# A change to a kernel

A Trainium2 kernel in Tile. Each change is traced through the code before it is run; then its result is given, and at the end why.

## The inputs

From the reference program:

~~~python
D_MODEL = 1024
BATCH = 1
SEQ = 128
DEPTH = 1
DEC_BATCH = 1
DEC_SEQ = 512
PAST_LEN = 128
GRID_W = 64
NA_HEADS = 8
HEAD_DIM = 64
NA_WIDTH = NA_HEADS * HEAD_DIM
WIN_R = 8
WIN_C = 16
ROPE_BASE = 10000.0
DN_HEADS = 8
DN_DK = 64
DN_DV = 64
DN_QK_WIDTH = DN_HEADS * DN_DK
DN_V_WIDTH = DN_HEADS * DN_DV
DN_CONV_CH = 2 * DN_QK_WIDTH + DN_V_WIDTH
CONV_W = 5
CHUNK = 64
D_FF = 4 * D_MODEL
N_MOD = 6
EPS = 1e-6
NEG_INF = -1e30
IN_SIZES = (NA_WIDTH, NA_WIDTH, NA_WIDTH, DN_CONV_CH, 2 * DN_HEADS, 2 * DN_HEADS, DN_V_WIDTH, D_MODEL, D_MODEL)
IN_COLS = 3 * NA_WIDTH + DN_CONV_CH + 4 * DN_HEADS + DN_V_WIDTH + 2 * D_MODEL
kernel_name = 'neighbourhood_deltanet_flow_step'
_drawn_inputs = setup_inputs
def setup_inputs(seed: int = 0) -> dict:
    key = jax.random.key(seed)
    ks = jax.random.split(key, 24)
    f32 = jnp.float32
    def nrm(k, shape, s):
        return jax.random.normal(k, shape, f32) * s
    dt = jnp.exp(jax.random.uniform(ks[16], (DEPTH, 2, DN_HEADS), f32, math.log(1e-3), math.log(1e-1)))
    return {
        'x_prompt': nrm(ks[0], (BATCH, SEQ, D_MODEL), 1.0),
        'x_sample': nrm(ks[1], (DEC_BATCH, DEC_SEQ, D_MODEL), 1.0),
        'c': nrm(ks[2], (DEC_BATCH, D_MODEL), 1.0),
        'cache_na_k': nrm(ks[3], (DEC_BATCH, DEPTH, NA_HEADS, PAST_LEN, HEAD_DIM), 1.0),
        'cache_na_v': nrm(ks[4], (DEC_BATCH, DEPTH, NA_HEADS, PAST_LEN, HEAD_DIM), 1.0),
        'state_delta': nrm(ks[5], (DEC_BATCH, DEPTH, 2, DN_HEADS, DN_DK, DN_DV), DN_DK ** -0.5),
        'c_ctx': nrm(ks[6], (D_MODEL,), 1.0),
        'w_ada': nrm(ks[7], (DEPTH, D_MODEL, N_MOD * D_MODEL), 0.5 * D_MODEL ** -0.5),
        'b_ada': nrm(ks[8], (DEPTH, N_MOD * D_MODEL), 0.02),
        'norm_pre1': 1.0 + nrm(ks[9], (DEPTH, D_MODEL), 0.05),
        'norm_post1': 1.0 + nrm(ks[10], (DEPTH, D_MODEL), 0.05),
        'norm_pre2': 1.0 + nrm(ks[11], (DEPTH, D_MODEL), 0.05),
        'norm_post2': 1.0 + nrm(ks[12], (DEPTH, D_MODEL), 0.05),
        'w_in': nrm(ks[13], (DEPTH, D_MODEL, IN_COLS), D_MODEL ** -0.5),
        'conv_w': nrm(ks[14], (DEPTH, CONV_W, DN_CONV_CH), CONV_W ** -0.5),
        'a_log': jnp.log(jax.random.uniform(ks[15], (DEPTH, 2, DN_HEADS), f32, 1.0, 16.0)),
        'dt_bias': dt + jnp.log(-jnp.expm1(-dt)),
        'dn_norm': 1.0 + nrm(ks[17], (DEPTH, DN_DV), 0.05),
        'na_rpb': nrm(ks[18], (DEPTH, NA_HEADS, 2 * WIN_R - 1, 2 * WIN_C - 1), 0.02),
        'w_ao': nrm(ks[19], (DEPTH, NA_WIDTH, D_MODEL), NA_WIDTH ** -0.5),
        'w_do': nrm(ks[20], (DEPTH, DN_V_WIDTH, D_MODEL), DN_V_WIDTH ** -0.5),
        'w_out': nrm(ks[21], (DEPTH, D_MODEL, D_MODEL), D_MODEL ** -0.5),
        'w_ff1': nrm(ks[22], (DEPTH, D_MODEL, D_FF), D_MODEL ** -0.5),
        'w_ff2': nrm(ks[23], (DEPTH, D_FF, D_MODEL), D_FF ** -0.5),
    }
def setup_inputs(seed=0):
    import zlib
    import numpy as np
    out = dict(_drawn_inputs(seed))
    spreads = {}
    factors = {'norm_post1': 3.523,
     'norm_pre2': 3.638,
     'norm_post2': 4.072,
     'dn_norm': 3.936,
     'na_rpb': 200.0,
     'cache_na_k': 2.699}
    for name, (base, spread) in spreads.items():
        noise = np.random.default_rng([zlib.crc32(name.encode()), seed]).standard_normal(out[name].shape)
        drawn = base * np.exp(spread * noise) if base else spread * noise
        out[name] = __import__('jax').numpy.asarray(drawn.astype(out[name].dtype))
    for name, factor in factors.items():
        out[name] = (out[name] * factor).astype(out[name].dtype)
    return out
~~~

## The kernel

This version passes the check below. Parts that the changes do not touch are left out, as marked.

~~~python
from contextlib import ExitStack
import numpy as np
import concourse.bass as bass
import concourse.tile as tile
from concourse import mybir
from concourse._compat import with_exitstack
F32 = mybir.dt.float32
F32R = mybir.dt.float32r
BF16 = mybir.dt.bfloat16
I32 = mybir.dt.int32
AF = mybir.ActivationFunctionType
ALU = mybir.AluOpType
AX = mybir.AxisListType
PSUM = bass.MemoryType.PSUM
P = 128
D = 1024
KT = 8
T = 640
HP = 4
EPS = 1e-6
# ... lines 21 to 27 stand in the diff
    p = np.arange(128)
    loc = p % 64
    same = (p[:, None] // 64) == (p[None, :] // 64)
    f64 = np.arange(64)
# ... lines 32 to 56 left out
    for i, parts in enumerate(packs):
        off = 0
        out = []
        for n, a in parts:
            a = np.asarray(a, np.float32)
            _CW[n] = (i, off, a.shape[1])
            off += a.shape[1]
            out.append(a)
        res.append(np.ascontiguousarray(np.concatenate(out, 1)))
# ... lines 66 to 82 left out
def body(ctx: ExitStack, tc: tile.TileContext, I, O, dbg=None):
    nc = tc.nc
    dbg = dbg or {}
    V, S, G, PE = nc.vector, nc.scalar, nc.gpsimd, nc.tensor
# ... lines 87 to 89 left out
    cpool = ctx.enter_context(tc.tile_pool(name="cpool", bufs=1))
    wpool = ctx.enter_context(tc.tile_pool(name="wpool", bufs=4))
    pp = ctx.enter_context(tc.tile_pool(name="pp", bufs=2, space=PSUM))
    def ps_mm():
        return pp.tile([P, 512], F32, tag="mm", name="ps_mm", bufs=2)
# ... lines 95 to 105 left out
    nc.scalar.dma_start(cst[0], I["consts0"])
# ... lines 107 to 114 left out
        V.tensor_scalar(i, x.bitcast(I32), 1, None, op0=ALU.logical_shift_right)
# ... lines 116 to 128 left out
        raw = pool[0].tile([P, 1024], F32, tag=tag, name="raw", bufs=pool[1])
# ... lines 130 to 132 left out
    def split(raw, kt, n, pool=None, eng=V):
        pool = pool or wpool
        hi = pool.tile([P, 1024], F32R, tag="whi", name="whi")
        lo = pool.tile([P, 1024], F32R, tag="wlo", name="wlo")
        S.copy(hi, raw)
        eng.tensor_tensor(lo, raw, hi.bitcast(F32), op=ALU.subtract)
        return [x.rearrange("p (k n) -> p k n", k=kt) for x in (hi, lo)]
    def load_w(src, kt, n, pool=None, eng=V):
        return split(load_raw(src), kt, n, pool, eng)
# ... lines 142 to 148 left out
    def mm3(out, pairs):
        n = len(pairs)
        for i, (ah, al, bh, bl) in enumerate(pairs):
# ... lines 152 to 157 left out
    mod1 = cpool.tile([P, 2, 8, 2], F32, tag="mod1", name="mod1")
    mod2 = cpool.tile([P, 2, 8, 2], F32, tag="mod2", name="mod2")
    g_d = tc.dram_tile([2, 2, D], F32, name="g_d")
    with tc.tile_pool(name="small0", bufs=1) as sp0:
        c2 = sp0.tile([P, 16], F32, tag="c2", name="c2")
        nc.scalar.dma_start(c2, I["c2"])
        nc.scalar.dma_start(b_ada, I["b_ada_c"])
        nc.scalar.dma_start(npre, I["norm_pre_c"])
        th0 = sp0.tile([P, 16], F32, tag="th0", name="th0")
        S.activation(th0, c2, AF.Tanh, scale=0.5)
        V.memset(csl, 0.0)
        V.scalar_tensor_tensor(th0, th0, 1.0, c2, op0=ALU.add, op1=ALU.mult)
        V.tensor_scalar(csl[:, :, 0:2], th0.rearrange("p (k r) -> p k r", r=2), 0.5, None, op0=ALU.mult)
    def ada_rows(c, pool):
        raws = [load_raw(I["w_ada"][c, :, i * 1024 : i * 1024 + 1024], tag=t).rearrange("p (k n) -> p k n", k=4)
                for i, t in enumerate(("whi", "wlo") if pool is gp else ("raw", "raw"))]
        ps = ps_mm()
        for k in range(KT):
            g = k % 4
            PE.matmul(ps[32 * g : 32 * g + 32, :256], csl[:, k, :], raws[k // 4][:, g, :],
                      start=(k < 4), stop=(k >= 4), tile_position=(0, 32 * g))
# ... lines 179 to 186 stand in the diff
        V.tensor_scalar(dst[:, 0, kk], pc[:, 0:2], b_ada[:, bcol + kk : bcol + kk + 1], None, op0=ALU.add)
# ... lines 188 to 195 stand in the diff
        for i, x in enumerate((gb, gn)):
            nc.sync.dma_start(x, I["gate_c"][which, j, i])
        V.tensor_tensor(gb, gb, pc[:2, :256], op=ALU.add)
        V.tensor_tensor(gb, gb, gn, op=ALU.mult)
        nc.sync.dma_start(g_d[which, :, j * 256 : j * 256 + 256], gb)
    def gate_bcast(which, pool):
        gB = pool.tile([P, 2, D], F32, tag="gB", name="gB", bufs=1)
        for r in range(2):
            nc.scalar.dma_start(gB[:, r], g_d[which, r : r + 1, :].to_broadcast([P, D]))
# ... lines 205 to 210 left out
    gp = gctx.enter_context(tc.tile_pool(name="gp", bufs=3, side="right", reuse_waits="tile"))
    rctx = ExitStack()
    tk = rctx.enter_context(tc.tile_pool(name="tk", bufs=1))
    ba = tk.tile([P, 5, 32], F32, tag="ba", name="ba")
    kqS = tk.tile([P, 2, HP, 644], F32, tag="kqS", name="kqS")
    kt = tk.tile([P, 5, 512], F32, tag="kt", name="kt")
    vt = tk.tile([P, 5, 512], F32, tag="vt", name="vt")
# ... lines 218 to 222 left out
    EgS = tk.tile([P, 10, 2, 4], F32, tag="EgS", name="EgS")
    SX = tk.tile([P, 10, 6, 8], F32, tag="SX", name="SX")
    rq2 = tk.tile([P, 10, 8], F32, tag="rq2", name="rq2")
    z_d = tc.dram_tile([P, 5, 512], F32, name="z_d")
    qk_d = tc.dram_tile([HP, 2, P, T], F32, name="qk_d")
# ... lines 228 to 235 left out
    with tc.tile_pool(name="xp", bufs=1, side="right") as xp:
        xh = [kqS.rearrange("p i a c -> p (i a c)")[:, i * 2560 : i * 2560 + 2560].rearrange("p (t c) -> p t c", t=5)
              for i in range(2)]
        xTs = [y.rearrange("p t c -> p (t c)").rearrange("p (k c) -> p k c", k=4) for y in (vt, kt)]
        xT = [y[:, k] for y in xTs for k in range(4)]
        rawp[:] = [xp, 6]
        with tc.manual_schedule(engines={mybir.EngineType.SP}):
            for t in range(5):
                for i in range(2):
                    nc.sync.dma_start(xh[i][:, t], I["x"][t, :, i * 512 : i * 512 + 512])
            ss = xp.tile([P, 5, 2], F32, tag="ss", name="ss")
            for a, b in ((0, 2), (2, 4), (4, 5)):
                for t in range(a, b):
                    for i in range(2):
                        sq = xp.tile([P, 512], F32, tag="xsq", name="xsq", bufs=2)
                        S.activation(sq, xh[i][:, t], AF.Square, accum_out=ss[:, t, i : i + 1])
                ms = xp.tile([P, 2], F32, tag="ms", name="ms", bufs=2)[:, : b - a]
                V.tensor_tensor(ms, ss[:, a:b, 0], ss[:, a:b, 1], op=ALU.add)
                V.tensor_scalar(ms, ms, 1.0 / D, EPS, op0=ALU.mult, op1=ALU.add)
                rr = newton_rsqrt(xp, ms, b - a, f"rr{a}")
# ... lines 256 to 264 left out
            AHEAD = 2
            for kk in range(KT + AHEAD):
                if kk in (1, 5):
# ... lines 268 to 274 stand in the diff
                if k % 2 == 0:
                    zh, zl = split(zw[k // 2], 2, 512, eng=G)
                hf = xp.tile([P, T], F32, tag="sq", name="hf", bufs=3)
                for r, sl in ((0, slice(0, 128)), (1, slice(128, 640))):
                    S.activation(hhi[:, k, sl], xT[k][:, sl], AF.Identity,
                                 scale=mod1[:, 1, k, r : r + 1], bias=mod1[:, 0, k, r : r + 1])
                    V.tensor_scalar(hf[:, sl], xT[k][:, sl], mod1[:, 1, k, r : r + 1], mod1[:, 0, k, r : r + 1],
# ... lines 282 to 289 left out
            nc.sync.dma_start(cst[1], I["consts1"])
            nc.sync.dma_start(dnw, I["dn_norm_b"])
            nc.sync.dma_start(ab[:, 0:32], I["a_dt"])
            nc.sync.dma_start(cw, I["conv_c"])
# ... lines 294 to 303 left out
    behind.append(lastd[0])
    for t in range(5):
# ... lines 306 to 308 left out
        S.activation(zt, ps, AF.Tanh, scale=0.5)
        V.scalar_tensor_tensor(zz, zt, 1.0, ps, op0=ALU.add, op1=ALU.mult)
        G.tensor_tensor(zz, zz, dnw, op=ALU.mult)
        nc.scalar.dma_start(z_d[:, t], zz)
    wba = cv.tile([P, KT, 32], F32, tag="wba", name="wba")
    with tc.issue_after(lastd[0]):
        nc.sync.dma_start(wba, I["w_ba"])
    baT = cv.tile([P, T], F32, tag="baT", name="baT")
    for half in range(2):
        a, w = HALVES[half]
        ps = ps_mm()
        for k2 in range(2):
            for i, y in enumerate((hhi, hlo)):
# ... lines 322 to 337 left out
    V.tensor_scalar(t1, t1, 1.0, None, op0=ALU.add)
# ... lines 339 to 341 left out
    S.activation(t2, t2, AF.Exp, scale=-1.0)
    V.tensor_scalar(t3, t2, 2.0, None, op0=ALU.add)
    V.reciprocal(t3, t3)
    V.tensor_tensor(t2, t2, t3, op=ALU.mult)
    V.tensor_tensor(t3, t2, t2, op=ALU.mult)
# ... lines 347 to 349 left out
        V.tensor_tensor(po, po, t3, op=ALU.mult)
        V.tensor_scalar(po, po, 2.0 / n, None, op0=ALU.add)
    V.tensor_tensor(po, po, t2, op=ALU.mult)
    V.scalar_tensor_tensor(po, t1, 0.0, po, op0=ALU.max, op1=ALU.add)
# ... lines 354 to 356 left out
    V.tensor_tensor(glo, gg, ghi.bitcast(F32), op=ALU.subtract)
# ... lines 358 to 373 left out
    for hq in range(2):
        hs = slice(64 * hq, 64 * hq + 64)
# ... lines 376 to 392 left out
    o, _ = _CW["h0"][1:]
    halves2 = cst[1][:, o + 127 : o + 129]
    for x in range(3):
# ... lines 396 to 431 left out
        if x < 2:
# ... lines 433 to 435 left out
            if x == 0:
                for y in (SF, SB):
                    G.tensor_copy(y[:, :, 5], rs)
                continue
            bb = bp.rearrange("p t (e h) -> p e t h", e=2)
            for d in range(2):
                G.tensor_tensor(bb[:, d], beta[:, :, 8 * d : 8 * d + 8], rs, op=ALU.mult)
            G.tensor_copy(SB[:, :, 4], bb[:, 1])
            for d in range(2):
                G.tensor_tensor(bb[:, d], bb[:, d], rs, op=ALU.mult)
            G.tensor_tensor(SF[:, :, 4], s4.rearrange("p (t h) -> p t h", t=5), rs, op=ALU.mult)
            G.tensor_copy(SF[:, :, 0], bb[:, 0])
            G.tensor_tensor(SF[:, :, 1], bb[:, 0], E4[:, 1], op=ALU.mult)
            G.tensor_tensor(SB[:, :, 2], bb[:, 1], E4[:, 2], op=ALU.mult)
            for par in range(2):
                sl = slice(64 * par, 64 * par + 64)
                G.tensor_copy(SX[sl, par : par + 9 : 2], SF[sl])
                G.tensor_copy(SX[sl, 1 - par], SB[sl, 0])
                G.tensor_copy(SX[sl, 3 - par : 10 - par : 2][:, ::-1], SB[sl, 1:5])
            V.scalar_tensor_tensor(rq2, SX[:, :, 5], 4.0 / 64, SX[:, :, 5], op0=ALU.mult, op1=ALU.mult)
    cbx.close()
    cvx.close()
    dump("vt", vt)
    od_d = tc.dram_tile([HP, P, T], F32, name="od_d")
    o_d = tc.dram_tile([5, P, 512], F32, name="o_d")
    gt_d = tc.dram_tile([16, P, T], F32, name="gt_d")
    dctx = ExitStack()
    dpx = ExitStack()
    dp = dpx.enter_context(tc.tile_pool(name="dp", bufs=1, side="right", reuse_waits="tile"))
    dn = dctx.enter_context(tc.tile_pool(name="dn", bufs=1, reuse_waits="tile"))
    rawp[:] = [gp, 2]
    idb = dn.tile([P, 128], BF16, tag="idb", name="idb")
    V.tensor_copy(idb, ident)
    negb = dn.tile([P, 2, 64], BF16, tag="negb", name="negb")
    V.tensor_copy(negb[:, 0], C("neg_up"))
    V.tensor_copy(negb[:, 1], C("neg_lo"))
    YZb = [[dn.tile([P, 512], F32, tag=f"YZ{d}{i}", name=f"YZ{d}{i}") for i in range(2)] for d in range(2)]
# ... lines 473 to 475 left out
    def bch(ap):
        return ap.unsqueeze(2).to_broadcast([P, 8, 64])
    def bcm(name):
        return C(name).unsqueeze(1).to_broadcast([P, 8, 64])
    def h8(ap):
        return ap.rearrange("p (h d) -> p h d", h=8)
    def tmp(name):
        return dp.tile([P, 512], F32, tag="tmp", name=name, bufs=2)
    def transpose4(src, out, ps=None):
        ps = ps_tp() if ps is None else ps
        for hp in range(HP):
            PE.transpose(ps[:, hp * 128 : hp * 128 + 128], src[:, hp * 128 : hp * 128 + 128], ident)
        S.copy(out.rearrange("p a b -> p (a b)"), ps)
    def decay(m, d, mv, stat, lower):
        ps = ps_tb() if (m, d) == (0, 1) else ps_tp()
        for i, g in enumerate((ghi, glo)):
            W = dp.tile([P, 512], F32R, tag="W", name="W", bufs=2)
            G.tensor_tensor(h8(W), bcm(mv), bch(g.bitcast(F32)[:, m, d * 8 : d * 8 + 8]), op=ALU.mult)
            PE.matmul(ps, MR[stat], W, start=(i == 0), stop=False)
        PE.matmul(h8(ps), idb, negb[:, lower].unsqueeze(1).to_broadcast([P, 8, 64]), start=False, stop=True)
# ... lines 496 to 500 left out
    HS = [slice(0, 64), slice(64, 128)]
    def grams(m):
        res = [ps_tp().rearrange("p (i a d) -> p i a d", i=2, a=4) for hq in range(2)]
        for hp in range(HP):
            for par in range(2):
                a = TS[m] + 64 * par
                for hq, hs in enumerate(HS):
                    PE.matmul(res[hq][HS[par], :, hp], kqS[hs, 0, hp, a : a + 64], kqS[hs, :, hp, a : a + 64], start=True, stop=True)
        return res
    QD = [slice(32 * i, 32 * i + 32) for i in range(4)]
# ... lines 511 to 517 stand in the diff
            known = m in seen
            if not known:
                seen.add(m)
            Dm = decay(m, d, "mv_le" if d == 0 else "mv_lt", "m_gt" if d == 0 else "m_ge", 0)
# ... lines 522 to 527 stand in the diff
                if known:
                    nc.scalar.dma_start(gst.rearrange("p q i a d -> p (q i a d)"), gr_d[m - 1])
                    gr = [gst[:, hq] for hq in range(2)]
                else:
                    gr = grams(m)
                    if mf != mb:
                        for hq in range(2):
                            S.copy(gst[:, hq], gr[hq])
                        nc.scalar.dma_start(gr_d[m - 1], gst.rearrange("p q i a d -> p (q i a d)"))
            for hq in range(2):
                V.tensor_tensor(hq_view(U[:, d])[:, hq], gr[hq][:, 0], hq_view(DB)[:, hq], op=ALU.mult)
            kq = dn.tile([P, 512], F32, tag="KQD", name=f"KQD{d}", bufs=4)
# ... lines 540 to 545 stand in the diff
        for b in range(1, 4):
            V.scalar_tensor_tensor(Ud, U5[:, b], C("blk")[:, b : b + 1], Ud, op0=ALU.mult, op1=ALU.add)
        V.tensor_tensor(Ud, Ud, C("s16").unsqueeze(1).to_broadcast([P, 16, 16]), op=ALU.mult)
        Y = dp.tile([P, 16, 16], F32, tag="Yd", name="Yd")
        V.tensor_copy(Y, C("i16").unsqueeze(2).to_broadcast([P, 16, 16]))
        for q in range(15, 0, -1):
            w = 16 - q
            tq = dp.tile([P, 16, 16], F32, tag="tq", name="tq")
            V.stream_shuffle(tq[:, q:, :].rearrange("p c u -> p (c u)"), Y[:, q:, :].rearrange("p c u -> p (c u)"),
                             [q] * 16 + [16 + q] * 16)
            V.tensor_tensor(tq[:, q:, :], tq[:, q:, :], Ud[:, :, q].unsqueeze(1).to_broadcast([P, w, 16]), op=ALU.mult)
            V.tensor_tensor(Y[:, q:, :], Y[:, q:, :], tq[:, q:, :], op=ALU.subtract)
        Yp = dp.tile([P, 16, 32], F32, tag="Yp", name="Yp")
        Yx = Y.rearrange("p c u -> p u c")
        for b in range(2):
            V.tensor_scalar(Yp[:, :, 16 * b : 16 * b + 16], Yx, C("blk2")[:, b : b + 1], None, op0=ALU.mult)
# ... lines 562 to 567 stand in the diff
            for qd in range(4):
                c0 = h * 64 + 32 * (qd % 2)
                PE.matmul(pg_[QD[qd], u * 32 : u * 32 + 32], U[32 * qd : 32 * qd + 16, d, c0 : c0 + 32],
# ... lines 571 to 576 stand in the diff
                PE.matmul(pc_[QD[qd], u * 32 : u * 32 + 32], Gm[QD[qd], u], Yp[QD[qd], u], start=True, stop=True,
                          tile_position=(32 * qd, 32 * qd))
# ... lines 579 to 584 stand in the diff
            for par in range(2):
                r1, r2 = QD[2 * par], QD[2 * par + 1]
                PE.matmul(pg2[r2, u * 32 : u * 32 + 32], U[r1, d, h * 64 + 32 : h * 64 + 64], Zp[r1, u], start=True, stop=True,
                          tile_position=(64 * par, 64 * par + 32))
        Gm = dp.tile([P, 16, 32], F32, tag="Gm", name="Gm")
# ... lines 590 to 595 stand in the diff
                r1, r2 = QD[2 * par], QD[2 * par + 1]
                PE.matmul(pc2[r1, h * 32 : h * 32 + 32], Gm[r2, h], Yp[r2, h], start=True, stop=True,
                          tile_position=(64 * par + 32, 64 * par))
                PE.matmul(pc2[r2, h * 32 : h * 32 + 32], Yp[r2, 8 + h], Gm[r2, 8 + h], start=True, stop=True,
                          tile_position=(64 * par + 32, 64 * par + 32))
        YZ = [YZb[d][buf] for d in range(2)]
        for qd in range(4):
            c0 = 32 * (qd % 2)
            V.tensor_copy(h8(YZ[0])[QD[qd], :, c0 : c0 + 32], Yp[QD[qd], 0:8])
            S.copy(h8(YZ[1])[QD[qd], :, c0 : c0 + 32], Zp[QD[qd], 8:16])
        for par in range(2):
# ... lines 607 to 626 stand in the diff
                for hp in range(HP):
                    for d in range(2):
                        a = TS[m[d]] + ts[d].start
                        for hq, hs in enumerate(HS):
                            PE.matmul(ps[hq][ts[d], i, hp], kqS[hs, i, hp, a : a + 64], St[hs, d, hp], start=True, stop=True)
            kS = dn.tile([P, 512], F32, tag="kS", name="kS", bufs=1)
# ... lines 633 to 680 stand in the diff
        else:
            S.copy(ot, o1)
        if first:
# ... lines 684 to 693 stand in the diff
        V.tensor_tensor(s8, s8, rq2, op=ALU.mult)
        V.tensor_scalar(s8, s8, EPS, None, op0=ALU.add)
        rs = newton_rsqrt(dn, s8, 8, "fo")
        V.tensor_tensor(rs, rs, rq, op=ALU.mult)
        zt = dn.tile([P, 512], F32, tag="fzt", name="fzt")
        for sl, mm in hv:
# ... lines 700 to 705 stand in the diff
            a = TILES[mm][0]
            nc.scalar.dma_start(od_d[:, :, a + sl.start : a + sl.stop].rearrange("a p t -> p a t"), oT[:, :, sl])
    def fill_v(c):
        w = load_tok(I["w_v"][c], 256)
        cs = slice(c * 256, c * 256 + 256)
        for t in range(5):
            ps = ps_mm()
            mm3(ps[:, :256], tok_pairs(t, w))
            vv = gp.tile([P, 320], F32, tag="gth", name="vv")
            S.copy(vv[:, :256], ps[:, :256])
# ... lines 716 to 721 stand in the diff
        for half in range(2):
            ps = ps_mm()
            mm3(ps[:, :320], feat_pairs(whi, wlo, half))
            vv = gp.tile([P, 320], F32, tag="gth", name="qk")
            S.activation(vv, ps[:, :320], AF.Copy, scale=(-0.125 if mi == 0 else 1.0))
# ... lines 727 to 732 stand in the diff
            th = gp.tile([P, 320], F32, tag="gth", name="gth")
            ps = ps_mm()
# ... lines 735 to 783 stand in the diff
    rctx.close()
    lctx = ExitStack()
    mctx = ExitStack()
    mb = mctx.enter_context(tc.tile_pool(name="mb", bufs=1, reuse_waits="tile"))
    brh = [None, mb.tile([P, HP, T], F32R, tag="aoh", name="aoh")][::-1]
    brl = [None, mb.tile([P, HP, T], F32R, tag="aol", name="aol")][::-1]
    dop = mb.tile([P, KT, T], F32, tag="dop", name="dop")
# ... lines 791 to 793 left out
    with (
        tc.tile_pool(name="at0", bufs=2, side="right", reuse_waits="tile") as at0,
        tc.tile_pool(name="at", bufs=2, side="right", reuse_waits="tile") as at,
    ):
# ... lines 798 to 807 left out
        nc.scalar.dma_start(rope, I["rope"])
        ckT = at0.tile([P, HP, 128], F32, tag="ckT", name="ckT", bufs=1)
        nc.scalar.dma_start(ckT, I["ckT"])
        cvt = at0.tile([P, 512], F32, tag="cvt", name="cvt", bufs=1)
        nc.scalar.dma_start(cvt, I["cv"])
# ... lines 813 to 817 left out
        swap = [16 + i for i in range(16)] + list(range(16))
        bi, bth = [0, 1], [None, None]
        for hp in range(HP):
# ... lines 821 to 823 left out
            for mi in range(2):
# ... lines 825 to 829 left out
                if mi == 0:
                    qb = at0.tile([P, T], F32, tag="qb", name="qb")
                    S.copy(qb[:, 0:128], x[:, 0:128])
                    G.tensor_tensor(x[:, 128:640], x[:, 128:640], rope[:, 0:512], op=ALU.mult)
# ... lines 834 to 836 left out
                else:
                    G.tensor_tensor(x[:, 128:640], x[:, 128:640], rope[:, 0:512], op=ALU.mult)
# ... lines 839 to 841 left out
            for b in range(5):
# ... lines 843 to 845 left out
                sps = [ps_tp() for _ in range(2)]
                if b < 4:
                    for hs, ps in zip(hh, sps):
                        kg = kT[hs, 128:640].rearrange("p (r c) -> p r c", r=8)
                        lq = qb[hs, 128 + 128 * b : 256 + 128 * b]
                        PE.matmul(ps[:, 0:256].rearrange("p (r c) -> p r c", r=8), lq, kg[:, :, W0[b] : W0[b] + 32], start=True, stop=True)
                    for hs, ps in zip(hh, sps):
                        PE.matmul(ps[:, 256:384], qb[hs, 128 + 128 * b : 256 + 128 * b], ckT[hs, hp, :], start=True, stop=True)
                else:
                    for hs, ps in zip(hh, sps):
                        PE.matmul(ps[:, :128], qb[hs, 0:128], kT[hs, 0:128], start=True, stop=True)
                pTs = []
                for hq, ps in enumerate(sps):
                    h = 2 * hp + hq
                    st = at.tile([P, 8], F32, tag="st", name="st", bufs=4)
                    pr = at.tile([P, 384], F32, tag="pr", name="pr", bufs=3)
                    if b < 4:
                        if b != 2:
                            bt = bias[bi[hq]]
                            bi[hq] = (bi[hq] + 2) % 4
                            nc.scalar.dma_start(bt[:, 0:256], I["bias"][h, (0, 1, 1, 2)[b]])
                            G.tensor_scalar(bt[:, 0:256], bt[:, 0:256], -1.0, None, op0=ALU.mult)
                            bth[hq] = bt
                        s = at.tile([P, 384], F32, tag="s", name="s")
                        V.tensor_tensor_reduce(s, ps[:, 0:384], bth[hq], 1.0, 3.0e38, ALU.add, ALU.min, st[:, 0:1])
                    else:
                        V.tensor_reduce(st[:, 0:1], ps[:, :128], axis=AX.X, op=ALU.min)
                        s = ps[:, :128]
                    S.activation(pr[:, :nk], s, AF.Exp, bias=st[:, 0:1], scale=-1.0, accum_out=st[:, 1:2])
                    V.reciprocal(st[:, 2:3], st[:, 1:2])
                    V.tensor_scalar(pr[:, :nk], pr[:, :nk], st[:, 2:3], None, op0=ALU.mult)
                    pt = ps_st(hq)
                    for j in range(nj):
                        PE.transpose(pt[:, j * 128 : j * 128 + 128], pr[:, j * 128 : j * 128 + 128], ident)
                    pT = at.tile([P, 384], F32, tag="pT", name="pT", bufs=3)
                    S.copy(pT[:, :nk], pt[:, :nk])
                    pTs.append(pT)
                po_ = ps_st(2) if b % 2 else ps_tb()
                for j in range(nj):
                    for hq, (hs, pT) in enumerate(zip(hh, pTs)):
                        h = 2 * hp + hq
# ... lines 887 to 892 left out
                        PE.matmul(po_[hs, :128], vv, pT[:, j * 128 : j * 128 + 128], start=(j == 0), stop=(j == nj - 1))
                if b < 4:
                    oh, ol, ov = oh_g[:, b], ol_g[:, b], po_[:, :128].rearrange("p (r c) -> p r c", r=8)
                else:
# ... lines 897 to 903 stand in the diff
    octx = ExitStack()
    wo = []
    def load_wo(n, pool):
        for _ in range(n):
            i = len(wo) // 4
            hi, lo = load_w(I["w_out"][i // 2, :, i % 2 * 1024 : i % 2 * 1024 + 1024], 4, 256, pool)
            wo.extend((hi[:, j], lo[:, j]) for j in range(4))
    if True:
        brh[1] = mc.tile([P, HP, T], F32R, tag="doh", name="doh")
        brl[1] = mc.tile([P, HP, T], F32R, tag="dol", name="dol")
        for hp in range(HP):
# ... lines 915 to 918 left out
        for i in (1, 0):
            if i == 0:
                mcx.close()
                gctx.close()
# ... lines 923 to 928 left out
            for c in range(4):
                whi, wlo = load_w(I["w_br"][i, c], HP, 256)
                if i == 0 and c == 3:
                    load_wo(3, woA)
                for mi in range(2):
# ... lines 934 to 936 left out
                    for t0, t1 in TG:
                        sl = slice(t0 * 128, t1 * 128)
                        w = (t1 - t0) * 128
                        ps = ps_mm()
                        mm3(ps[:, :w], [(whi[:, k, mi * 128 : mi * 128 + 128], wlo[:, k, mi * 128 : mi * 128 + 128],
                                         brh[i][:, k, sl], brl[i][:, k, sl]) for k in range(HP)])
                        ga, da = g[:, sl], dop[:, j, sl]
                        V.scalar_tensor_tensor(da if i else ga, ga, 1.0, ps[:, :w], op0=ALU.add, op1=ALU.mult)
                        if i == 0:
                            mh, ml = mhi[:, t0:t1, j], mlo[:, t0:t1, j]
                            G.tensor_tensor(da, da, ga, op=ALU.add)
                            S.copy(mh, by_tile(da))
                            V.tensor_tensor(ml, by_tile(da), mh.bitcast(F32), op=ALU.subtract)
    mctx.close()
    hctx.close()
# ... lines 952 to 954 left out
    with (
        octx,
        tc.tile_pool(name="woB", bufs=5, side="right", reuse_waits="tile") as woB,
        tc.tile_pool(name="my", bufs=2, reuse_waits="tile") as my,
    ):
        gB1 = gate_bcast(0, my)
        load_wo(5, woB)
        for t in range(5):
            r = 0 if t == 0 else 1
            x1 = my.tile([P, D], F32, tag="x1", name="x1")
            nc.scalar.dma_start(x1, I["x"][t])
# ... lines 966 to 978 left out
            for i in range(2):
                sl = slice(i * 512, i * 512 + 512)
# ... lines 981 to 1036 left out
    def ff1(g):
# ... lines 1038 to 1043 left out
        def prod(raw, B, ps, first=True):
# ... lines 1045 to 1059 left out
        def done(out, op=ALU.min):
# ... lines 1061 to 1077 left out
        G.tensor_tensor(S2, A12, S2, op=ALU.add)
# ... lines 1079 to 1098 left out
        res = {"pr": fprompt(c, [fa.tile([P, 4, 128], F32R, tag="pr" + n, name="pr" + n, bufs=2) for n in "hl"])}
# ... lines 1100 to 1133 left out
        def prod(name, w, ps, dst, first=True, new=False):
# ... lines 1135 to 1156 left out
        G.tensor_tensor(T2, B21, T2, op=ALU.add)
# ... lines 1158 to 1160 left out
        prompt(1, split(B12, 2, 512, eng=G), b22)
# ... lines 1162 to 1195 left out
    with tc.tile_pool(name="fin", bufs=2, side="right", reuse_waits="tile") as fin_:
        gB2 = gate_bcast(1, fin_)
        w = {(kh, nh): split(w2_raw(7, kh, nh), 2, 512) for nh in range(2) for kh in range(2)}
        for blk in (None, (0, 0), (1, 0), (0, 1), (1, 1)):
            r = 0 if blk is None else 1
            if blk is None:
                parts = [(slice(0, 128), 0, slice(0, 128))]
                y = [R[4][:, n] for n in range(2)]
                lhs = [[x[:, k] for x in fpr] for k in range(4)]
            else:
                th, pair = blk
                parts = [(slice(64 * j, 64 * j + 64), 1 + 2 * pair + j, slice(64 * th, 64 * th + 64)) for j in range(2)]
# ... lines 1208 to 1228 left out
            for i in range(2):
                sl = slice(i * 512, i * 512 + 512)
# ... lines 1231 to 1235 left out
def _layout(i):
# ... lines 1237 to 1272 left out
    st = i["state_delta"][0, 0]
# ... lines 1274 to 1293 left out
def kernel(**inputs):
# ... lines 1295 to 1298 left out
    arrays, I, O = {}, {}, {}
    for n, v in a.items():
        arrays[f"in_{n}_dram"] = v
        I[n] = nc.dram_tensor(f"in_{n}_dram", v.shape, mybir.dt.from_np(v.dtype), kind="ExternalInput").ap()
    for n, s in _OUT.items():
        O[n] = nc.dram_tensor(f"out_{n}_dram", s, F32, kind="ExternalOutput").ap()
# ... lines 1305 to 1310 left out
    st = np.asarray(r["out_st_dram"]).reshape(2, 64, 8, 64).transpose(0, 2, 1, 3).reshape(1, 1, 2, 8, 64, 64)
# ... lines 1312 to 1318 left out
~~~

## The check

Each version is built for the chip and then run in the instruction-level simulator with its race detector on. The run must end, and the outputs must be finite and agree with the reference within bounds. A version can fail by a data race, a semaphore race, a deadlock, NaN or inf, wrong values, a read of memory that it has not written, or a refusal by the build. The simulator fills memory that was never written with NaN and refuses most reads of bytes that still belong to an earlier tile. Tile gives a tile its slot at its first write; tiles of one tag take their slots in the order in which the code first writes them, while other ready work may be reordered; a deadlock over slots is found when the kernel is built.

## Change 1, to the kernel above

~~~diff
--- before.py
+++ after.py
@@ -21,7 +21,7 @@
 NEG = -1e30
 TILES = [(0, 128), (128, 128), (256, 128), (384, 128), (512, 128)]
 HALVES = [(0, 320), (320, 320)]
-FILL = "qvmvmqmaqmmqggmmgqaq.gamgagq...aag.gggggg.q.g...aga...g..."
+FILL = ("qv", "vqmqmqmqmqmqmqmgmgagagagagagagaggagggggg")
 PAIRS = [(0, 0), (1, 4), (2, 3), (3, 2), (4, 1)]
 _CW = {}
 def _const_arrays():
@@ -179,8 +179,7 @@
         rows = pool.tile([P, 256], F32, tag="gth", name="adarow", bufs=3)
         S.copy(rows, ps[:, :256])
         return rows
-    def ada_cols(c, kk, dst, bcol, nsel, pool):
-        rows = ada_rows(c, pool)
+    def ada_cols(rows, kk, dst, bcol, nsel, pool):
         pc = ps_mm()
         for i in range(2):
             PE.matmul(pc[:, 2 * i : 2 * i + 2], rows[:, i * 128 : i * 128 + 128], C("sel"), start=True, stop=True)
@@ -188,8 +187,7 @@
         t = pool.tile([P, 2], F32, tag="adat", name="adat", bufs=2)
         V.tensor_scalar(t, pc[:, 2:4], b_ada[:, bcol + 8 + kk : bcol + 9 + kk], 1.0, op0=ALU.add, op1=ALU.add)
         V.tensor_scalar(dst[:, 1, kk], t, npre[:, nsel * 8 + kk : nsel * 8 + kk + 1], None, op0=ALU.mult)
-    def ada_gate(which, j, pool):
-        rows = ada_rows(16 + 4 * which + j, pool)
+    def ada_gate(rows, which, j, pool):
         pc = ps_mm()
         PE.matmul(pc[:2, :256], C("sel"), rows, start=True, stop=True)
         gb, gn = [pool.tile([2, 256], F32, tag="gth", name="gbn", bufs=3) for i in range(2)]
@@ -268,7 +266,7 @@
                     for i in range(2):
                         zw[kk // 4 * 2 + i] = load_raw(I["w_z"][kk // 4 * 2 + i], pool=(cv, 4))
                 if kk < KT:
-                    ada_cols(kk, kk, mod1, 0, 0, xp)
+                    ada_cols(ada_rows(kk, xp), kk, mod1, 0, 0, xp)
                 k = kk - AHEAD
                 if k < 0:
                     continue
@@ -511,7 +509,7 @@
     seen = set()
     gr_d = tc.dram_tile([4, P, 1024], F32, name="gr_d")
     def prep(mf, mb, buf):
-        U = dp.tile([P, 2, 512], F32, tag="U", name="U", bufs=1)
+        U = dp.tile([P, 2, 512], F32, tag="U", name="U", bufs=2)
         KQD = []
         gr = None
         for d, m in ((0, mf), (1, mb)):
@@ -522,6 +520,7 @@
             DB = tmp("DB")
             G.tensor_tensor(h8(DB), h8(Dm), bch(bp[:, m, d * 8 : d * 8 + 8]), op=ALU.mult)
             if d == 1:
+                yield
                 Dm = decay(m, 1, "mv_ge", "m_lt", 1)
             if gr is None or mf != mb:
                 gst = dp.tile([P, 2, 2, 4, 64], F32, tag="gst", name="gst")
@@ -540,6 +539,8 @@
             for hq in range(2):
                 V.tensor_tensor(hq_view(kq)[:, hq], gr[hq][:, 1], hq_view(Dm)[:, hq], op=ALU.mult)
             KQD.append(kq)
+            if d == 0:
+                yield
         U5 = U.rearrange("p d (h b c) -> p b (d h) c", h=8, b=4)
         Ud = dp.tile([P, 16, 16], F32, tag="Ud", name="Ud")
         V.tensor_scalar(Ud, U5[:, 0], C("blk")[:, 0:1], None, op0=ALU.mult)
@@ -562,6 +563,7 @@
         Zp = dp.tile([P, 16, 32], F32, tag="Zp", name="Zp")
         flat = lambda t: t.rearrange("p u c -> p (u c)")
         V.transpose(flat(Zp), flat(Yp))
+        yield
         pg_ = ps_tb()
         for u in range(16):
             d, h = u // 8, u % 8
@@ -571,6 +573,7 @@
                           Zp[32 * qd : 32 * qd + 16, u], start=True, stop=True, tile_position=(32 * qd, 32 * qd))
         Gm = dp.tile([P, 16, 32], F32, tag="Gm", name="Gm")
         S.copy(flat(Gm), pg_)
+        yield
         pc_ = ps_tb()
         for u in range(16):
             for qd in range(4):
@@ -579,6 +582,7 @@
         V.tensor_tensor(Yp[:, :, 16:32], Yp[:, :, 16:32], pc_.rearrange("p (u c) -> p u c", u=16)[:, :, 16:32], op=ALU.subtract)
         Zp = dp.tile([P, 16, 32], F32, tag="Zp", name="Zp")
         V.transpose(flat(Zp), flat(Yp))
+        yield
         pg2 = ps_tb()
         for u in range(16):
             d, h = u // 8, u % 8
@@ -590,6 +594,7 @@
         for par in range(2):
             r2 = QD[2 * par + 1]
             S.copy(flat(Gm)[r2], pg2[r2])
+        yield
         pc2 = ps_tb()
         for h in range(8):
             for par in range(2):
@@ -607,20 +612,23 @@
             r1, r2 = QD[2 * par], QD[2 * par + 1]
             S.activation(h8(YZ[0])[r1, :, 32:64], pc2[r1, :256].rearrange("p (h c) -> p h c", h=8), AF.Copy, scale=-1.0)
             S.activation(h8(YZ[1])[r2, :, 0:32], pc2[r2, :256].rearrange("p (h c) -> p h c", h=8), AF.Copy, scale=-1.0)
-        return dict(YZ=YZ, KQD=KQD, m=(mf, mb))
+        prs.append(dict(YZ=YZ, KQD=KQD, m=(mf, mb)))
     def halves(si, m):
         a = si % 2
         return [(slice(64 * a, 64 * a + 64), m[0]), (slice(64 - 64 * a, 128 - 64 * a), m[1])]
-    def step(si, pr, St, first, last=False):
+    def rhs(si, m):
+        r = dn.tile([P, 512], F32, tag="r", name="r", bufs=2)
+        for d, (sl, mm) in enumerate(halves(si, m)):
+            G.tensor_tensor(h8(r)[sl], h8(vt[:, mm])[sl], bch(SX[:, si, 4])[sl], op=ALU.mult)
+        return r
+    def step(si, pr, r, st, first, last=False):
         m = pr["m"]
+        St = st[0]
         hv = halves(si, m)
         ts = [h[0] for h in hv]
         fx = [SX[:, si, i] for i in range(6)]
         def bhq(f, hq):
             return f[:, hq::2].unsqueeze(2).to_broadcast([P, 4, 64])
-        r = dn.tile([P, 512], F32, tag="r", name="r", bufs=1)
-        for d in range(2):
-            G.tensor_tensor(h8(r)[ts[d]], h8(vt[:, m[d]])[ts[d]], bch(fx[4])[ts[d]], op=ALU.mult)
         if St is not None:
             ps = [ps_st(2 * hq).rearrange("p (i a d) -> p i a d", i=2, a=4) for hq in range(2)]
             for i in range(2):
@@ -633,48 +641,52 @@
             for hq in range(2):
                 V.tensor_tensor(hq_view(kS)[:, hq], ps[hq][:, 0], bhq(fx[2], hq), op=ALU.mult)
             V.tensor_tensor(r, r, kS, op=ALU.subtract)
+            yield
         pv = ps_st(1)
         for h in range(8):
             hc = slice(h * 64, h * 64 + 64)
             for d in range(2):
                 PE.matmul(pv[ts[d], hc], pr["YZ"][d][ts[d], hc], r[ts[d], hc], start=True, stop=True)
+        if not last:
+            vd = dn.tile([P, 512], F32, tag="vd", name="vd", bufs=1)
+            V.tensor_tensor(h8(vd), h8(pv), bch(fx[1]), op=ALU.mult)
+        vn = dn.tile([P, 512], F32, tag="vn", name="vn", bufs=1)
+        V.tensor_tensor(h8(vn), h8(pv), bch(fx[0]), op=ALU.mult)
         if St is not None:
             qS = dn.tile([P, 512], F32, tag="qS", name="qS", bufs=1)
             for hq in range(2):
                 V.tensor_tensor(hq_view(qS)[:, hq], ps[hq][:, 1], bhq(fx[3], hq), op=ALU.mult)
         if not last:
-            vd = dn.tile([P, 512], F32, tag="vd", name="vd", bufs=1)
-            V.tensor_tensor(h8(vd), h8(pv), bch(fx[1]), op=ALU.mult)
-        vn = dn.tile([P, 512], F32, tag="vn", name="vn", bufs=1)
-        V.tensor_tensor(h8(vn), h8(pv), bch(fx[0]), op=ALU.mult)
-        Sn = None
+            Sn = dn.tile([P, 2, HP, 64], F32, tag="S", name="S", bufs=2)
+            if St is not None:
+                G.tensor_tensor(Sn.rearrange("p e a d -> p (e a) d"), St.rearrange("p e a d -> p (e a) d"),
+                                bch(EgS[:, si].rearrange("p e a -> p (e a)")), op=ALU.mult)
+        ot = dn.tile([P, 512], F32, tag="ot", name="ot", bufs=2)
+        if not first:
+            for sl, mm in hv:
+                nc.scalar.dma_start(ot[sl], o_d[mm, sl])
+            if St is not None:
+                G.tensor_tensor(ot, ot, qS, op=ALU.add)
+        yield
         if not last:
-            Sn = dn.tile([P, 2, HP, 64], F32, tag="S", name="S", bufs=2)
             pS = [ps_st(2 * d)[:, :256].rearrange("p (a d) -> p a d", a=4) for d in range(2)]
             for hp in range(HP):
                 for hq, hs in enumerate(HS):
                     hc = slice(128 * hp + 64 * hq, 128 * hp + 64 * hq + 64)
                     for d in range(2):
                         PE.matmul(pS[d][hs, hp], kt[ts[d], m[d], hc], vd[ts[d], hc], start=True, stop=True)
-            if St is not None:
-                G.tensor_tensor(Sn.rearrange("p e a d -> p (e a) d"), St.rearrange("p e a d -> p (e a) d"),
-                                bch(EgS[:, si].rearrange("p e a -> p (e a)")), op=ALU.mult)
             for d in range(2):
                 if St is not None:
                     V.tensor_tensor(Sn[:, d], Sn[:, d], pS[d], op=ALU.add)
                 else:
                     S.copy(Sn[:, d], pS[d])
+            st[0] = Sn
         o1 = ps_st(1)
         for h in range(8):
             hc = slice(h * 64, h * 64 + 64)
             for d in range(2):
                 PE.matmul(o1[ts[d], hc], pr["KQD"][d][ts[d], hc], vn[ts[d], hc], start=True, stop=True)
-        ot = dn.tile([P, 512], F32, tag="ot", name="ot", bufs=2)
         if not first:
-            for sl, mm in hv:
-                nc.scalar.dma_start(ot[sl], o_d[mm, sl])
-            if St is not None:
-                G.tensor_tensor(ot, ot, qS, op=ALU.add)
             V.tensor_tensor(ot, ot, o1, op=ALU.add)
         elif St is not None:
             V.tensor_tensor(ot, qS, o1, op=ALU.add)
@@ -684,10 +696,9 @@
             for sl, mm in hv:
                 nc.scalar.dma_start(o_d[mm, sl], ot[sl])
         else:
-            fin.append(lambda: finish_o(ot, hv, fx[5], rq2[:, si]))
-        return Sn
+            fin.append(finish_o(ot, hv, fx[5], rq2[:, si]))
     def finish_o(ot, hv, rq, rq2):
-        fz = dn.tile([P, 512], F32, tag="vd", name="fz")
+        fz = dn.tile([P, 512], F32, tag="fz", name="fz")
         S.activation(fz, ot, AF.Square)
         s8 = dn.tile([P, 8], F32, tag="fs8", name="fs8", bufs=2)
         V.tensor_reduce(s8, h8(fz), axis=AX.X, op=ALU.add)
@@ -700,6 +711,9 @@
             nc.scalar.dma_start(zt[sl], z_d[sl, mm])
         G.tensor_tensor(h8(zt), h8(zt), bch(rs), op=ALU.mult)
         V.tensor_tensor(ot, ot, zt, op=ALU.mult)
+        yield
+        yield
+        yield
         oT = dn.tile([P, HP, 128], F32, tag="fzt", name="oT")
         transpose4(ot, oT)
         for sl, mm in hv:
@@ -716,6 +730,7 @@
             nc.sync.dma_start(v_d[t, :, cs], vv[:, :256])
             if t == 0:
                 nc.sync.dma_start(O["vc"][:, cs], vv[:, :256])
+            yield
     def fill_qk(i):
         hp, mi = i // 2, i % 2
         whi, wlo = load_w(I["w_qk"][i], KT, 128)
@@ -727,6 +742,7 @@
             nc.sync.dma_start(qk_d[hp, mi, :, half * 320 : half * 320 + 320], vv)
             if mi == 1 and half == 0:
                 nc.sync.dma_start(O["kc"][hp], vv[:, 0:128])
+            yield
     def fill_gate(j):
         whi, wlo = load_w(I["w_gate"][j], KT, 128)
         for half in range(2):
@@ -735,49 +751,88 @@
             mm3(ps[:, :320], feat_pairs(whi, wlo, half))
             S.activation(th, ps[:, :320], AF.Tanh, scale=0.5)
             nc.sync.dma_start(gt_d[j, :, half * 320 : half * 320 + 320], th)
+            yield
     def fill_mod(i):
-        ada_cols(8 + i, i, mod2, 24, 1, gp)
+        rows = ada_rows(8 + i, gp)
+        yield lambda: ada_cols(rows, i, mod2, 24, 1, gp)
     def fill_ada(i):
-        ada_gate(i // 4, i % 4, gp)
-    cnt = dict.fromkeys("vqgma", 0)
-    fns = dict(v=fill_v, q=fill_qk, g=fill_gate, m=fill_mod, a=fill_ada)
-    segs = FILL.split(".")
-    def fill():
-        for ch in segs.pop(0) if segs else "":
-            fns[ch](cnt[ch])
+        rows = ada_rows(16 + i, gp)
+        yield lambda: ada_gate(rows, i // 4, i % 4, gp)
+    def dense(kinds):
+        cnt = cnts
+        fns = dict(v=fill_v, q=fill_qk, g=fill_gate, m=fill_mod, a=fill_ada)
+        late = None
+        for ch in kinds:
+            i = cnt[ch]
             cnt[ch] += 1
-    def ahead(f, offset, *args):
+            for new in fns[ch](i):
+                if late:
+                    late()
+                late = new
+                yield
+        if late:
+            late()
+    cnts = dict.fromkeys("vqgma", 0)
+    prs, fin = [], []
+    def ahead(offset, *gens):
         with tc.high_priority(offset=offset):
-            return f(*args)
-    fin = []
-    fill()
-    prs = ahead(prep, 3000, *PAIRS[0], 0)
-    St = None
-    for n in range(5):
-        nxt = ahead(prep, 3000, *PAIRS[n + 1], (n + 1) % 2) if n < 4 else None
-        if n == 3:
-            dpx.close()
-        fill()
-        for a in range(2):
-            done, fin[:] = list(fin), []
-            St = ahead(step, 3000, 2 * n + a, prs, St, (a == 0) if n == 0 else n <= 2, n == 4 and a == 1)
-            for f in done:
-                ahead(f, 3000)
-            fill()
-        if n == 0:
-            so, si_ = [x.rearrange("(e k) (a q v) -> q k e a v", e=2, q=2, v=64) for x in (O["st"], I["state"])]
-            for d in range(2):
-                for hq, hs in enumerate(HS):
-                    nc.scalar.dma_start(so[hq, :, d], St[hs, d])
-            St = dn.tile([P, 2, HP, 64], F32, tag="S", name="S0", bufs=2)
-            for d in range(2):
-                for hq, hs in enumerate(HS):
-                    nc.scalar.dma_start(St[hs, d], si_[hq, :, d])
-        prs = nxt
-    for f in fin:
-        ahead(f, 3000)
-    while len(segs) > 1:
-        fill()
+            for g in gens:
+                next(g, None)
+    for _ in dense(FILL[0]):
+        pass
+    with tc.manual_schedule(engines={mybir.EngineType.PE}):
+        units = dense(FILL[1])
+        fins = []
+        def slot(*parts):
+            for off, g in parts:
+                ahead(off, g)
+            fins.extend(fin)
+            fin.clear()
+            for f in fins:
+                ahead(3000, f)
+            ahead(4000, units)
+        preps = [prep(*PAIRS[n], n % 2) for n in range(5)]
+        for n in (0, 1):
+            for _ in range(3):
+                slot((3000, preps[n]))
+        for _ in range(4):
+            slot()
+        for _ in range(4):
+            slot((3000, preps[0]))
+        st = [None]
+        r = rhs(0, PAIRS[0])
+        for n in range(5):
+            P1, P2 = [preps[i] if i < 5 else iter(()) for i in (n + 1, n + 2)]
+            for a in range(2):
+                si = 2 * n + a
+                s_ = step(si, prs[n], r, st, (a == 0) if n == 0 else n <= 2, si == 9)
+                for i in range(0 if st[0] is not None else 1, 3):
+                    slot((5000, s_))
+                    if i == 1 and si < 9:
+                        with tc.high_priority(offset=4500):
+                            r = rhs(si + 1, PAIRS[(si + 1) // 2])
+                    if n == 4 and i == 2:
+                        slot()
+            if n == 0:
+                so, si_ = [x.rearrange("(e k) (a q v) -> q k e a v", e=2, q=2, v=64) for x in (O["st"], I["state"])]
+                for d in range(2):
+                    for hq, hs in enumerate(HS):
+                        nc.scalar.dma_start(so[hq, :, d], st[0][hs, d])
+                st[0] = dn.tile([P, 2, HP, 64], F32, tag="S", name="S0", bufs=2)
+                for d in range(2):
+                    for hq, hs in enumerate(HS):
+                        nc.scalar.dma_start(st[0][hs, d], si_[hq, :, d])
+            if n < 3:
+                slot((3000, P2))
+            if n < 4:
+                for i in range(4):
+                    slot((3000, P1), *([(3000, P2)] if i < 2 else []))
+            if n == 3:
+                dpx.close()
+        for _ in range(3):
+            slot()
+    for _ in units:
+        pass
     dump("od", od_d)
     behind.clear()
     dctx.close()
@@ -897,7 +952,6 @@
                     oh, ol, ov = brh[0][:, hp, 0:128], brl[0][:, hp, 0:128], po_[:, :128]
                 S.copy(oh, ov)
                 V.tensor_tensor(ol, ov, oh.bitcast(F32), op=ALU.subtract)
-    fill()
     TG = [(0, 3), (3, 5)]
     def by_tile(ap):
         return ap.rearrange("p (t c) -> p t c", c=128)
~~~

### Trace

1. The hunks, in order.
   - FILL becomes a pair of strings.
   - `ada_cols` and `ada_gate` take `rows`, and the mod1 call passes `ada_rows(kk, xp)`.
   - `prep` becomes a generator with yields, and tag "U" goes to bufs=2.
   - `rhs` splits off the `r` tile (bufs=2).
   - `step` becomes a generator: vd and vn move before qS, the Sn scaling and ot loads move earlier, and the state passes through `st`.
   - `finish_o` becomes a generator, and fz gets its own tag in dn.
   - The fills yield per unit, and mod/ada return a late lambda.
   - The driver is rewritten with `slot`, and PE is under `manual_schedule`.
   - The `fill()` after attention goes.

2. Fill counts. FILL[0] has one q and one v. FILL[1] is v, then "qm" seven times, then "gm", then eight g and seven a alternating, then "ga", then six g. Totals are v=2, q=8, m=8, g=1+8+1+6=16, a=8. `gt_d` has 16 rows, `qk_d` needs 4*2, mod2 has 8 columns, and the gates are `i // 4, i % 4` for 0..7. All indices are in range. `for _ in units: pass` runs the remainder before `rctx.close()`, so the removed `fill()` leaves nothing unissued.

3. Tag "gth" in gp, bufs=3. A unit "a" followed by "g" writes rows, th, gb, gn. Could gn wait on something behind it? It takes a slot released by the matmul on rows or by the DMA of th. Neither reads gb or gn: `PE.matmul(pc[:2, :256], C("sel"), rows, ...)` needs only rows and a "mm" bank. No cycle.

4. Segments of `prep`, counted by its yields.
   - s1: d=0, up to `if d == 0: yield`.
   - s2: first half of d=1, up to `yield` before `Dm = decay(m, 1, ...)`.
   - s3: second decay, grams, `Ud`, `Y`, the shuffle loop, `Yp`, and the first `Zp` through `V.transpose(flat(Zp), flat(Yp))`.
   - s4: pg_ and Gm.
   - s5: pc_, the Yp update, and a second `Zp` tile.
   - s6: pg2, Gm.
   - s7: pc2, the YZ copies, and `prs.append`.
   That is seven `next` calls.

5. Driver, first trips. `for n in (0, 1): for _ in range(3)` issues prep0 s1-s3, then prep1 s1-s3. Four empty slots follow, then four with preps[0]: s4-s7. `prs[0]` exists before `step` reads it. In trip n=0, P1=preps[1] gets s4-s7 and P2=preps[2] gets s1, then s2 and s3. The same holds for n=1 and 2. At n=3 only preps[4] s4-s7 runs, then `dpx.close()`. `prs` fills in the order 0..4. Counts agree.

6. U and KQD over two preps in flight. U has two slots; prep2's U is first written after prep0 s6, its last reader. KQD has bufs=4: prep0 and prep1 use all four, and prep2's first kq comes after step 1's o1 matmuls in PE order. Both close.

7. Yp, with dp `bufs=1` and no bufs on the tile. Code order of first writes is Yp of prep0 (s3), then Yp of prep1 (s3). Yp of prep0 is still used in s5 (`Yp[:, :, 16:32]`) and s7 (`PE.matmul(pc2[r1, ...], Gm[r2, h], Yp[r2, h], ...)` and the copies to YZ). So the first write to prep1's Yp waits until prep0's s7 has run. By itself this is only a wait: prep1's s1-s3 PE work is decays and grams, which do not read Yp, so PE reaches prep0 s4.

8. Zp, also one slot. Does its order agree with that wait? First writes in code order are Zp-a of prep0 (s3), Zp-a of prep1 (s3), then Zp-b of prep0 (s5). Tiles of one tag are first written in code order, so Zp-b of prep0 must follow Zp-a of prep1. Zp-a of prep1 is the transpose of prep1's Yp, so it needs that Yp, which needs the release of prep0's Yp.
   That release needs pc2 of prep0, which reads Gm, copied from pg2; pg2 reads `Zp[r1, u]`, which is Zp-b of prep0. The chain returns to its start:
   Zp-a(1) → Yp(1) → release Yp(0) → pc2(0) → Gm(0) → pg2(0) → Zp-b(0) → Zp-a(1).
   A second tie closes it as well. The single Zp slot held by Zp-a(1) frees only after pg_ of prep1, in s4. In the manual PE order that stands behind prep0's pg2, which itself needs Zp-b(0).

9. Could different priorities break the cycle? Both preps are issued at offset 3000, and a priority alters neither a data dependency nor the one-slot order. The idle slots between add only fill units and no dp tile. Nothing in steps 4 and 5 places prep0 s5 before prep1 s3.

10. A steady trip for comparison, n=0. Slot i=1 issues P1 s5, then P2 s3. Zp-b of prep1 precedes Zp-a of prep2, and P2's Yp waits only for P1 s7, which needs neither Yp nor Zp of prep2: the P2 decay and grams ahead of it in PE order do not read them. This part is acyclic, so the fault is confined to the prologue, where prep1 is run through s3 before prep0's s5.

11. Remaining places.
   - `step` has two segments when st[0] is None, otherwise three, and `range(0 if st[0] is not None else 1, 3)` matches.
   - ps_st(0) and ps_st(2) are held across a yield, but qS reads them before pS is written in the last segment.
   - r(si+1) is issued after pv(si) and has two slots.
   - `finish_o`: fzt has one slot. An older generator's oT comes three slots after its zt, and `fins` advances the older one before the newer, so oT precedes the next zt. The last one gets one extra slot plus three, reaching its fourth segment.
   - ot has two slots: ot(si) ends with `V.tensor_tensor(ot, ot, zt, ...)` before ot(si+2).
   - The state stores read st[0] before S0 replaces it.
   - fz is a new 2 KiB per partition, and U adds 4 KiB. The whole space total cannot be formed from the printed lines.

12. Weighing. Values, indices and generator counts agree. The Zp/Yp cycle in the prologue holds on every schedule under the one-tag order and is met at slot allocation, when the kernel is built. Space in dp is a weaker, unresolved second. The forecast is a deadlock over slots found at build time.

Verdict before the run: it deadlocks (chance of passing: 8 in 100).

### Result

The version deadlocked.

~~~text
DeadlockException: Deadlock detected!
Tile r_3205 (needed by I-3206, InstTensorTensor from kernel.py::622) is waiting for a slot of tag 'r' (without tag= or offset=, a tile's tag is its name) of pool 'dn' (bufs=2); all of that tag's slots are held by r_2942, r_3009.
Tile W_3432 (needed by I-3433, InstTensorTensor from kernel.py::491) is waiting for a slot of tag 'W' (without tag= or offset=, a tile's tag is its name) of pool 'dp' (bufs=2); all of that tag's slots are held by W_3311, W_3314.
Tile Yd_3595 (needed by I-3596, InstTensorCopy from kernel.py::551) is waiting for a slot of tag 'Yd' (without tag= or offset=, a tile's tag is its name) of pool 'dp' (bufs=1); all of that tag's slots are held by Yd_2412.
Tile whi_3165 (needed by I-3167, InstTensorCopy from kernel.py::137) is waiting for a slot of tag 'whi' (without tag= or offset=, a tile's tag is its name) of pool 'wpool' (bufs=4); all of that tag's slots are held by raw_2927, raw_3118, whi_2778, whi_2970.
Tile raw_3795 (needed by I-3796, InstDMACopy from kernel.py::131) is waiting for a slot of tag 'raw' (without tag= or offset=, a tile's tag is its name) of pool 'gp' (bufs=2); all of that tag's slots are held by raw_3163, raw_3443.
Tile Yp_2474 (needed by I-2475, InstTensorScalarPtr from kernel.py::562) is waiting for a slot of tag 'Yp' (without tag= or offset=, a tile's tag is its name) of pool 'dp' (bufs=1); all of that tag's slots are held by Yp_2228.
If the tiles on a line above must be live at the same time, raise bufs= for their tag or give some of them another tag.
  line 1359, in kernel: with tile.TileContext(nc, schedule_with_timeline_sim=True) as tc:
~~~

## Trying a fix

Step 8 found this: Yp_2474 of pair 1, written at line 562, waits for Yp_2228 of pair 0; the other five lines follow from that stall. The repair must place pair 0's second Zp before pair 1's first, without another slot in dp.

~~~diff
--- before.py
+++ after.py
@@ -793,11 +793,11 @@
             ahead(4000, units)
         preps = [prep(*PAIRS[n], n % 2) for n in range(5)]
-        for n in (0, 1):
-            for _ in range(3):
+        for n, segs in ((0, 3), (1, 2)):
+            for _ in range(segs):
                 slot((3000, preps[n]))
         for _ in range(4):
             slot()
-        for _ in range(4):
-            slot((3000, preps[0]))
+        for i in range(4):
+            slot((3000, preps[0]), *([(3000, preps[1])] if i == 1 else []))
         st = [None]
         r = rhs(0, PAIRS[0])
~~~

Pair 1's third segment now follows pair 0's fifth in one slot, as in the steady trips, so Zp is written in an order that lets pair 0 finish and release Yp. Each generator still advances seven times. DB of pair 1 lives longer in tmp, but pair 0's last four segments use no tmp. One slot fewer only moves fill units later. A space total or a hidden cycle in the driver remains the main risk. Chance of passing: 72 in 100.

The patched version passed the check.

The pass confirms that the new order removes the cycle and that the check finds no second fault behind it. The patch cures the fault and gives up pair 1's third segment ahead of the idle slots, plus one of 14 prologue slots; it was not run on a chip. "The repair must place pair 0's second Zp before pair 1's first, without another slot in dp" is too strong: a second slot for both `Yp` and `Zp` would also open the cycle.

## Why change 1 failed

The rule stands under "The check": tiles of one tag are first written in code order, so a one-slot tag deadlocks when an older instance still has to write a tile behind a newer one that waits on it. In the first kernel the same single slots were safe because `prep` ran whole, so in code order prep 0 finished with both tags before prep 1 began.

On a chip. The build stops while the instructions are being ordered, so no program exists and nothing reaches a chip.

The trace in hindsight. The forecast was right, and step 8 decided it. Step 7 named the exact wait that the message prints for `Yp`. The message has no line for `Zp`; that link of the cycle is read from the code, and the pass of the patch bears it out. One detail of step 11 is false: `ot` does not end with `V.tensor_tensor(ot, ot, zt, ...)`, because `transpose4(ot, oT)` reads it three slots later. That transpose still comes before the first write of ot(si+2) in code order, so the conclusion about `ot` stands. The recounts hold: seven segments per prep, v=2, q=8, m=8, g=16 and a=8. The space count in step 11 leaves out the second `r` slot, another 2 KiB per partition in `dn`. Step 12 left space open. The patched version keeps the second `U` and `r` slots and the `fz` tag and still builds, so space was no fault. It also keeps one slot each for `Yp` and `Zp`, so its pass bears out step 10, which judged the later trips acyclic.

To carry over. When a routine becomes a generator and two of its instances are interleaved, list for each tag that they share the tiles' first writes in the new code order, and count its slots. A newer tile may wait for an older one's slot. Check that nothing the older instance still has to do to free that slot must itself wait for the newer tile, whether through the order of first writes, a full tag or an engine's fixed order.
